# Stick-breaking attention: shared partial sum over the last two key blocks, feeding key blocks 0 and 1 in the remain matmuls

A Trainium2 kernel in raw Bass, reviewed for correctness before it was run.

## The reference

~~~python
import jax, jax.numpy as jnp
from jax import lax
import numpy as np
D_MODEL = 1024
BATCH = 1
SEQ = 512
DEPTH = 2
ATT_HEAD_DIM = 64
ATT_DIM = D_MODEL // 2
ATT_HEADS = ATT_DIM // ATT_HEAD_DIM
Q_BLOCK = 128
CONV_DIM = D_MODEL // 2
CONV_WIDTH = 3
POOL_WINDOWS = (2, 4, 8, 16)
N_POOL_GROUPS = len(POOL_WINDOWS)
POOL_DIM = D_MODEL // 2
POOL_GROUP_DIM = POOL_DIM // N_POOL_GROUPS
N_BRANCHES = 3
BRANCH_DIM = D_MODEL // 2
IN_COLS = 3 * ATT_DIM + 3 * CONV_DIM + POOL_DIM + N_BRANCHES * D_MODEL
PEER_HEADS = 8
N_KEYS = 128
N_EXPERTS = N_KEYS * N_KEYS
PEER_QUERY_DIM = 256
PEER_HALF_DIM = PEER_QUERY_DIM // 2
PEER_TOPK = 16
PEER_TOKEN_CHUNK = 128
PLE_DIM = 256
RMS_EPS = 1e-6
kernel_name = "hybrid_stickbreak_conv_pool_peer"
def rmsnorm(x, g):
    xf = x.astype(jnp.float32)
    y = xf * lax.rsqrt(jnp.mean(xf * xf, axis=-1, keepdims=True) + RMS_EPS)
    return (y * g.astype(jnp.float32)).astype(x.dtype)
def stick_breaking_attention(q, k, v):
    b, h, s, dh = q.shape
    nb = s // Q_BLOCK
    scale = dh ** -0.5
    q_blocks = q.reshape(b, h, nb, Q_BLOCK, dh).transpose(2, 0, 1, 3, 4)
    k_pos = jnp.arange(s)
    def block(args):
        blk, q_blk = args
        q_pos = blk * Q_BLOCK + jnp.arange(Q_BLOCK)
        mask = k_pos[None, :] < q_pos[:, None]
        z = jnp.einsum('bhqd,bhkd->bhqk', q_blk, k).astype(jnp.float32) * scale
        log_beta = jax.nn.log_sigmoid(z)
        log_stay = jnp.where(mask, jax.nn.log_sigmoid(-z), 0.0)
        log_remain = lax.cumsum(log_stay, axis=3, reverse=True) - log_stay
        w = jnp.where(mask, jnp.exp(log_beta + log_remain), 0.0)
        return jnp.einsum('bhqk,bhkd->bhqd', w.astype(v.dtype), v)
    out = lax.map(block, (jnp.arange(nb), q_blocks))
    return out.transpose(1, 2, 0, 3, 4).reshape(b, h, s, dh)
def causal_short_conv(u, w):
    s = u.shape[1]
    up = jnp.pad(u, ((0, 0), (CONV_WIDTH - 1, 0), (0, 0)))
    return sum(w[j] * up[:, j:j + s] for j in range(CONV_WIDTH))
def causal_pool_mixer(u, pool_w):
    s = u.shape[1]
    pos = jnp.arange(s)
    outs = []
    for gi, win in enumerate(POOL_WINDOWS):
        ug = u[..., gi * POOL_GROUP_DIM:(gi + 1) * POOL_GROUP_DIM].astype(jnp.float32)
        cs = jnp.cumsum(ug, axis=1)
        shifted = jnp.pad(cs, ((0, 0), (win, 0), (0, 0)))[:, :s]
        count = jnp.minimum(pos + 1, win).astype(jnp.float32)
        pooled = (cs - shifted) / count[None, :, None] - ug
        outs.append(jnp.einsum('bsc,cd->bsd', pooled.astype(u.dtype), pool_w[gi]))
    return jnp.concatenate(outs, axis=-1)
def peer_ffn(xn, w_query, sub_keys, expert_u, expert_v):
    b, s, d = xn.shape
    q = jnp.einsum('bsd,dn->bsn', xn, w_query).reshape(b, s, PEER_HEADS, 2, PEER_HALF_DIM)
    scores = jnp.einsum('bshpc,hpkc->bshpk', q, sub_keys).astype(jnp.float32)
    half_vals, half_idx = lax.top_k(scores, PEER_TOPK)
    cand_vals = (half_vals[..., 0, :, None] + half_vals[..., 1, None, :]).reshape(
        b, s, PEER_HEADS, PEER_TOPK * PEER_TOPK)
    cand_idx = (half_idx[..., 0, :, None] * N_KEYS + half_idx[..., 1, None, :]).reshape(
        b, s, PEER_HEADS, PEER_TOPK * PEER_TOPK)
    top_vals, top_pos = lax.top_k(cand_vals, PEER_TOPK)
    expert_idx = jnp.take_along_axis(cand_idx, top_pos, axis=-1)
    gates = jax.nn.softmax(top_vals, axis=-1)
    n_chunks = (b * s) // PEER_TOKEN_CHUNK
    n_sel = PEER_HEADS * PEER_TOPK
    xc = xn.reshape(n_chunks, PEER_TOKEN_CHUNK, d)
    ic = expert_idx.reshape(n_chunks, PEER_TOKEN_CHUNK, n_sel)
    gc = gates.reshape(n_chunks, PEER_TOKEN_CHUNK, n_sel).astype(xn.dtype)
    def chunk(args):
        x_t, i_t, g_t = args
        u = jnp.take(expert_u, i_t, axis=0)
        act = jax.nn.gelu(jnp.einsum('ted,td->te', u, x_t)) * g_t
        return jnp.einsum('te,ted->td', act, jnp.take(expert_v, i_t, axis=0))
    return lax.map(chunk, (xc, ic, gc)).reshape(b, s, d)
def setup_inputs(seed: int = 0) -> dict:
    key = jax.random.key(seed)
    ks = jax.random.split(key, 20)
    def nrm(k, shape, scale):
        return jax.random.normal(k, shape, jnp.float32) * scale
    return {
        "x": nrm(ks[0], (BATCH, SEQ, D_MODEL), 1.0),
        "p": nrm(ks[1], (DEPTH, BATCH, SEQ, PLE_DIM), 1.0),
        "norm_mix": 1.0 + nrm(ks[2], (DEPTH, D_MODEL), 0.02),
        "w_in": nrm(ks[3], (DEPTH, D_MODEL, IN_COLS), D_MODEL ** -0.5),
        "q_norm": 1.0 + nrm(ks[4], (DEPTH, ATT_HEAD_DIM), 0.02),
        "k_norm": 1.0 + nrm(ks[5], (DEPTH, ATT_HEAD_DIM), 0.02),
        "conv_w": nrm(ks[6], (DEPTH, CONV_WIDTH, CONV_DIM), CONV_WIDTH ** -0.5),
        "pool_w": nrm(ks[7], (DEPTH, N_POOL_GROUPS, POOL_GROUP_DIM, POOL_GROUP_DIM), POOL_GROUP_DIM ** -0.5),
        "pool_scale": 1.0 + nrm(ks[8], (DEPTH, POOL_DIM), 0.02),
        "w_branch": nrm(ks[9], (DEPTH, N_BRANCHES, BRANCH_DIM, D_MODEL), BRANCH_DIM ** -0.5),
        "w_out": nrm(ks[10], (DEPTH, D_MODEL, D_MODEL), D_MODEL ** -0.5),
        "norm_ffn": 1.0 + nrm(ks[11], (DEPTH, D_MODEL), 0.02),
        "w_query": nrm(ks[12], (DEPTH, D_MODEL, PEER_HEADS * PEER_QUERY_DIM), D_MODEL ** -0.5),
        "sub_keys": nrm(ks[13], (DEPTH, PEER_HEADS, 2, N_KEYS, PEER_HALF_DIM), PEER_HALF_DIM ** -0.5),
        "expert_u": nrm(ks[14], (DEPTH, N_EXPERTS, D_MODEL), D_MODEL ** -0.5),
        "expert_v": nrm(ks[15], (DEPTH, N_EXPERTS, D_MODEL), PEER_HEADS ** -0.5),
        "norm_ple": 1.0 + nrm(ks[16], (DEPTH, D_MODEL), 0.02),
        "w_ple_gate": nrm(ks[17], (DEPTH, D_MODEL, D_MODEL), D_MODEL ** -0.5),
        "w_ple_proj": nrm(ks[18], (DEPTH, PLE_DIM, D_MODEL), PLE_DIM ** -0.5),
    }
def reference(x, p, norm_mix, w_in, q_norm, k_norm, conv_w, pool_w, pool_scale, w_branch,
              w_out, norm_ffn, w_query, sub_keys, expert_u, expert_v, norm_ple,
              w_ple_gate, w_ple_proj):
    b, s, _ = x.shape
    splits = np.cumsum([ATT_DIM, ATT_DIM, ATT_DIM, CONV_DIM, CONV_DIM, CONV_DIM, POOL_DIM])
    h = x
    for i in range(DEPTH):
        xn = rmsnorm(h, norm_mix[i])
        proj = jnp.einsum('bsd,dn->bsn', xn, w_in[i])
        q, k, v, cb, cc, cu, pu, gate_logits = jnp.split(proj, splits, axis=-1)
        def heads(t):
            return t.reshape(b, s, ATT_HEADS, ATT_HEAD_DIM).transpose(0, 2, 1, 3)
        qh = rmsnorm(heads(q), q_norm[i])
        kh = rmsnorm(heads(k), k_norm[i])
        att = stick_breaking_attention(qh, kh, heads(v))
        att = att.transpose(0, 2, 1, 3).reshape(b, s, ATT_DIM)
        conv = cb * causal_short_conv(cc * cu, conv_w[i])
        pool = causal_pool_mixer(pu, pool_w[i]) * pool_scale[i]
        branches = jnp.stack([att, conv, pool], axis=2)
        branch_d = jnp.einsum('bsjc,jcd->bsjd', branches, w_branch[i])
        gates = jax.nn.sigmoid(gate_logits.reshape(b, s, N_BRANCHES, D_MODEL))
        mixed = jnp.sum(gates * branch_d, axis=2)
        h = h + jnp.einsum('bsd,de->bse', mixed, w_out[i])
        h = h + peer_ffn(rmsnorm(h, norm_ffn[i]), w_query[i], sub_keys[i], expert_u[i], expert_v[i])
        ple_gate = jax.nn.sigmoid(jnp.einsum('bsd,de->bse', rmsnorm(h, norm_ple[i]), w_ple_gate[i]))
        h = h + ple_gate * jnp.einsum('bsr,rd->bsd', p[i], w_ple_proj[i])
    return h
_drawn_inputs = setup_inputs
def setup_inputs(seed=0):
    import zlib
    import numpy as np
    out = dict(_drawn_inputs(seed))
    spreads = {}
    factors = {'q_norm': 4.365, 'k_norm': 4.07, 'pool_scale': 2.696, 'norm_ple': 32.829}
    for name, (base, spread) in spreads.items():
        noise = np.random.default_rng([zlib.crc32(name.encode()), seed]).standard_normal(out[name].shape)
        drawn = base * np.exp(spread * noise) if base else spread * noise
        out[name] = __import__('jax').numpy.asarray(drawn.astype(out[name].dtype))
    for name, factor in factors.items():
        out[name] = (out[name] * factor).astype(out[name].dtype)
    return out
~~~

## The kernel before

This version passed the check below.

Parts that the change does not touch are left out, as marked.

~~~python
import concourse.bass as bass
from concourse import mybir
from contextlib import ExitStack, contextmanager
P = 128
D, SEQ, DEPTH = 1024, 512, 2
DC = D // P
DH, SCALE_ROOT = 64, 8.0
NBLK = SEQ // P
PAIRS = 4
GROUPS = 4
NB = 3
HP, NK, TOPK = 16, 128, 16
PH = HP // 2
SLOTS = PH * TOPK
EPS = 1e-6
RING, RAW, AHEAD = 8, 4, 4
EG = 4
NG = NK // EG
MT = 3
M = MT * P
N_MIX = 0
N_GATE = N_MIX + 8 * PAIRS
N_BR = N_GATE + NB * DC
N_OUT = N_BR + NB * DC // 2
N_QRY = N_OUT + DC
N_U = N_QRY + HP
N_V = N_U + NK
N_PT = N_V + NK
N_PLE = N_PT + 4
T = N_PLE + DC
assert T % RING == 0 and N_U % RING == 4 and N_V % RING == 4
EARLY = 15
LAST_E = 2 * (EARLY - 1)
X_ODD = N_U + EARLY * EG
X_END = X_ODD + 12 * (EARLY - 1)
assert X_END + 7 * EG == N_PT and NG == 2 * EARLY + 2
TURNS = ((12, 8), (12, 19), (9, 29))
HOT_E, POOL_E, LAST_T = 36, 124, 116
EXP_TAIL = 110
V_MIX = 0
V_BR = V_MIX + 8 * PAIRS
V_OUT = V_BR + NB * DC
V_QRY = V_OUT + DC
V_ADD = V_QRY + HP
V_ALL = V_ADD + DC
X_READ = (NB + 2) * (DC - 1)
A_U = NB * DC
EARLY_PJ = 4
A_PLE = A_U + NK
A_ALL = A_PLE + DC
assert V_ALL % 4 == 0
C_GAIN = 0
C_QG = C_GAIN + DEPTH * 3 * DC
C_KG = C_QG + DEPTH
C_CW = C_KG + DEPTH
C_PS = C_CW + DEPTH * GROUPS * 3
C_WIN = C_PS + DEPTH * GROUPS
C_CNT = C_WIN + GROUPS
C_EPS = C_CNT + GROUPS * 16
C_QEPS = C_EPS + 1
NVEC = C_QEPS + 1
TB = 32
NTB = M // TB
QUADS = M // 4
HOT_END = HOT_E + QUADS * 2 // 3
HOT_PARTS = ((HOT_E, (EARLY * EG - HOT_E) // 8), (EARLY * EG, (HOT_END - EARLY * EG) // 8))
assert TB // 4 == DC and HOT_END < EXP_TAIL < LAST_T and (POOL_E - AHEAD) % 8 == 0
def quads_at(e):
    k = (e - HOT_E) % 8
    first = (e - HOT_E) // 8 * 12 + k // 2 * 3 + k % 2 * 2
    return range(first, first + 2 - k % 2)
DVE_LAYER, DVE_PAIR, DVE_TURN = 213, 14, 2
LOWEST = -3.0e38
class Steps:
    def __init__(self, eng, sem, passed):
        self.eng, self.sem, self.base, self.k, self.passed = eng, sem, 0, 0, passed
    def link(self, ins, apart=False):
        self.k += 1
        ins.then_inc(self.sem, 1)
        self.eng.wait_ge(self.sem, self.base + self.k)
        if apart:
            self.eng.sem_inc(self.passed, 1)
    @contextmanager
    def loop(self, trips, per, start=0):
        base, k = self.base, self.k
        with self.eng.Fori(start, start + trips) as i:
            self.base, self.k = i * per + (base + k - start * per), 0
            yield i
            assert self.k == per, f"steps in this loop: {self.k}"
        self.base, self.k = base, k + trips * per
def trunk_kernel(nc, xT, stream, keys, vec, out):
    f32, f32r, u32 = mybir.dt.float32, mybir.dt.float32r, mybir.dt.uint32
    ALU, ACT, AX = mybir.AluOpType, mybir.ActivationFunctionType, mybir.AxisListType
    gate_table = nc.dram_tensor("gate_table", (NTB, P, NK * TB), f32, kind="Internal").ap()
    early = nc.dram_tensor("early", (P, NK, SEQ), f32, kind="Internal").ap()
# ... lines 96 to 103 left out
    KB = 1024
# ... lines 105 to 127 left out
    sqs = sb("sqs", o_t + 36 * KB, [P, SEQ])
    rs = [sb("rs_mix", o_t + 29 * KB // 2, [P, SEQ]), sb("rs_ffn", o_t + 36 * KB + 512, [P, SEQ]), sb("rs_ple", o_t + 8 * KB, [P, SEQ])]
    rs2 = sb("rs2", o_t + 12800, [P, SEQ])
    rsT = sb("rsT", o_c + 3776, [P, NBLK])
    xn = [sb(f"xn{c}", o, [P, SEQ]) for c, o in enumerate(
        [o_r + 24 * KB + 2 * KB * c for c in range(4)] + [o_t + 32 * KB, o_t + 34 * KB, o_t + 39 * KB, o_t + 41 * KB])]
    def packed(name, off, dt=f32):
        return [sb(f"{name}{s}", off + 4 * sum(SEQ - z * P for z in range(s)), [P, SEQ - s * P], dt) for s in range(NBLK)]
    attS = [packed(f"attS{h}_", o_r + 5 * KB * h) for h in range(2)]
    attSl = [packed(f"attSl{h}_", o_r + 5 * KB * h, f32r) for h in range(2)]
    attW = [packed(f"attW{h}_", o_r + 5 * KB * h) for h in range(2)]
    attSh = [packed(f"attSh{h}_", o_r + (10 + 5 * h) * KB, f32r) for h in range(2)]
    rest = [sb(f"rest{h}", o_r + 20 * KB + 3 * KB * h, [P, 3 * P]) for h in range(2)]
    restl = [sb(f"restl{h}", o_r + 20 * KB + 3 * KB * h, [P, 3 * P], f32r) for h in range(2)]
    resth = [sb(f"resth{h}", o_r + 43 * KB // 2 + 3 * KB * h, [P, 3 * P], f32r) for h in range(2)]
    vT = sb("vT", o_t + 33 * KB // 2, [P, SEQ])
    qrs = sb("qrs", o_r + 20 * KB, [P, SEQ])
    ksq = sb("ksq", o_r + 22 * KB, [P, SEQ])
    qb = sb("qb", o_r + 24 * KB, [P, SEQ])
    kb = sb("kb", o_r + 26 * KB, [P, SEQ])
    vb = sb("vb", o_r + 28 * KB, [P, NBLK, P])
    ccb = sb("ccb", o_r + 30 * KB, [P, SEQ])
    uc = sb("uc", o_t, [P, 2 + SEQ])
    pw = sb("pw", o_t + 2112, [P, 5, 16 + SEQ])
    pfirst = sb("pfirst", o_t + 2112 + 10560, [P, 16])
    pv = sb("pv", o_r + 20 * KB, [P, SEQ])
    ph = sb("ph", o_r + 24 * KB, [P, SEQ], f32r)
    pl = sb("pl", o_r + 22 * KB, [P, SEQ], f32r)
    BR = sb("BR", o_b, [P, NB, GROUPS, SEQ])
    G3 = sb("G3", o_r, [P, NB, DC, SEQ])
    mh = sb("mh", o_r + 16 * KB, [P, DC, SEQ], f32r)
# ... lines 159 to 163 left out
    SC = sb("SC", o_t, [P, NBLK, HP, NK])
# ... lines 165 to 182 left out
    LB = sb("LB", o_r + 24 * KB, [P, 2, 4, 2, NK], f32r)
# ... lines 184 to 204 left out
    with ctx:
        banks = ctx.enter_context(nc.psum_tensor("banks", [P, 8, SEQ], f32))
# ... lines 207 to 211 left out
        def sem(name):
            return ctx.enter_context(nc.semaphore(name))
# ... lines 214 to 226 left out
        passed = sem("passed")
        sq_ready, sq_used, root_ready = sem("sq_ready"), sem("sq_used"), sem("root_ready")
        xn_ready, xh_ready, xl_ready, x_read = sem("xn_ready"), sem("xh_ready"), sem("xl_ready"), sem("x_read")
        rs_ready, rs_turned = sem("rs_ready"), sem("rs_turned")
        gate_scaled, ple_scaled, pj_out = sem("gate_scaled"), sem("ple_scaled"), sem("pj_out")
        ple_added = sem("ple_added")
        scale_ready, square_ready = sem("scale_ready"), sem("square_ready")
        qk_sq, qk_ssq, qk_root, qk_ready = sem("qk_sq"), sem("qk_ssq"), sem("qk_root"), sem("qk_ready")
        v_turned, v_ready = sem("v_turned"), sem("v_ready")
        def two(name):
            return [sem(f"{name}{h}") for h in range(2)]
        z_ready, abs_ready, ln_ready, sp_ready = two("z_ready"), two("abs_ready"), two("ln_ready"), two("sp_ready")
        sp_masked, arg_ready, w_ready, w_masked = two("sp_masked"), two("arg_ready"), two("w_ready"), two("w_masked")
        sp_hi, sp_lo, signs_ready = two("sp_hi"), two("sp_lo"), sem("signs_ready")
        rest_begun, rest_ready, rest_hi, rest_lo = two("rest_begun"), two("rest_ready"), two("rest_hi"), two("rest_lo")
        pv_ready, pv_taken = sem("pv_ready"), sem("pv_taken")
        pooled, pooled_hi, pooled_lo = sem("pooled"), sem("pooled_hi"), sem("pooled_lo")
        br_hi, br_lo, mix_ready, mix_hi, mix_lo = sem("br_hi"), sem("br_lo"), sem("mix_ready"), sem("mix_hi"), sem("mix_lo")
        sc_high = sem("sc_high")
        keys_hi, keys_lo, qh_ready, scores_out, sc_ready = sem("keys_hi"), sem("keys_lo"), sem("qh_ready"), sem("scores_out"), sem("sc_ready")
        top_ready, ex_ready, slots_ready, turned, tabs_ready = sem("top_ready"), sem("ex_ready"), sem("slots_ready"), sem("turned"), sem("tabs_ready")
        found_ready = sem("found_ready")
        hot_ready, hot_added, gates_low = sem("hot_ready"), sem("hot_added"), sem("gates_low")
        hot_used = sem("hot_used")
        staged = sem("staged")
        table_out = [sem("table_out0"), sem("table_out1")]
        gate_in = [sem("gate_in0"), sem("gate_in1")]
        early_in, early_out = [sem("early_in0"), sem("early_in1")], [sem("early_out0"), sem("early_out1")]
        a_ready, ah_ready, al_ready = sem("a_ready"), sem("ah_ready"), sem("al_ready")
        exp_ready, dve_step, pool_step = two("exp_ready"), sem("dve_step"), sem("pool_step")
        block = ctx.enter_context(nc.Block())
        def score_bank(k):
            return 6 if k == HP - 2 else 4 - k % 2 * 2
        def late_bank(m):
            return bank[(1, 0, 7, 3)[m - EARLY_PJ]]
# ... lines 262 to 295 left out
        def _(pool):
# ... lines 297 to 308 left out
            pool.affine_select(out=negtri[:, :], in_=negones[:, :], compare_op=ALU.is_ge, fill=0.0,
                               base=0, pattern=[[-1, P]], channel_multiplier=1).then_inc(const_ready, 1)
            def keep_later(buf, sb_, done):
                d = buf[sb_][:, 0:P]
                pool.affine_select(out=d, in_=d, compare_op=ALU.is_gt, fill=0.0,
                                   base=0, pattern=[[1, P]], channel_multiplier=-1).then_inc(done, 1)
            def gather_squares(o):
                pool.wait_ge(sq_ready, o * DC + 2)
                pool.tensor_tensor(sqs[:, :], sq[:, 0, :], sq[:, 1, :], ALU.add).then_inc(sq_used, 2)
                for c in range(2, DC - 1):
                    pool.wait_ge(sq_ready, o * DC + c + 1)
                    pool.wait_ge(sq_used, 2 + o * DC + c)
                    pool.tensor_tensor(sqs[:, :], sqs[:, :], sq[:, c % 2, :], ALU.add).then_inc(sq_used, 1)
            gather_squares(0)
            with pool.Fori(0, DEPTH) as l:
                with pool.Fori(0, PAIRS) as b:
                    a = l * (4 * PAIRS) + b * 4
                    for h in range(2):
                        for i, s in enumerate(reversed(range(NBLK))):
                            pool.wait_ge(sp_ready[h], a + i + 1)
                            apart(pool)
                            if s == 1:
                                pool.affine_select(out=rest[h][:, 0:P], in_=attS[h][s][:, 0:P], compare_op=ALU.is_gt, fill=0.0,
                                                   base=0, pattern=[[1, P]], channel_multiplier=-1).then_inc(rest_begun[h], 1)
                            keep_later(attS[h], s, sp_masked[h])
                    for h in range(2):
                        for i, s in enumerate(reversed(range(NBLK))):
                            pool.wait_ge(w_ready[h], a + i + 1)
                            apart(pool)
                            keep_later(attW[h], s, w_masked[h])
                gather_squares(l * 3 + 1)
                def split(k, i=0):
                    n = l * T + i * 8 + k
                    pool.wait_ge(hi_split, n + 1)
                    pool.tensor_tensor(lo[k % RING][:, :], raw[k % RAW][:, :], hi[k % RING][:, :].bitcast(f32),
                                       ALU.subtract).then_inc(lo_split, 1)
                pool.wait_ge(lo_split, RAW + l * T + N_U + AHEAD)
                apart(pool)
                with pool.Fori(0, (POOL_E - AHEAD) // 8) as c:
# ... lines 348 to 374 left out
        def _(act):
# ... lines 376 to 382 left out
            def split(l, k, i=0):
# ... lines 384 to 386 left out
                act.wait_ge(tile_done, n + 1)
                act.activation(hi[k % RING][:, 0:w], raw[k % RAW][:, 0:w], ACT.Copy).then_inc(hi_split, 1)
            def square(l, k, c):
                if k == 0:
# ... lines 391 to 397 left out
            def round_h(l, k, c):
                gain = vt[:, bass.ds(l * (3 * DC) + C_GAIN + k * DC + c, 1)]
                act.activation(xh[:, c, :], hT[:, c, :], ACT.Copy, scale=gain).then_inc(xh_ready, 1)
            def root(l, k):
                act.wait_ge(sq_used, 2 + (l * 3 + k) * DC + DC)
# ... lines 403 to 416 left out
            act.wait_ge(const_ready, 1)
            act.activation(tri_r[:, :], negtri[:, :], ACT.Copy).then_inc(signs_ready, 1)
            act.activation(ones_r[:, :], negones[:, :], ACT.Copy).then_inc(signs_ready, 1)
            with act.Fori(0, DEPTH) as l:
                root(l, 0)
                act.wait_ge(scale_ready, l + 1)
                act.activation(rs2[:, :], rs[0][:, :], ACT.Square).then_inc(square_ready, 1)
                with act.Fori(0, PAIRS) as b:
# ... lines 425 to 438 left out
                    split(l, 6, b)
                    a = l * (4 * PAIRS) + b * 4
                    def decay(h):
                        for i, s in enumerate(in_turn):
                            act.wait_ge(abs_ready[h], a + i + 1)
                            act.activation(attS[h][s][:, :], attS[h][s][:, :], ACT.Exp, scale=-1.0)\
                               .then_inc(exp_ready[h], 1)
                    def logs(h):
                        for i, s in enumerate(reversed(range(NBLK))):
                            act.wait_ge(exp_ready[h], a + (1, 3, 3, 4)[i])
                            act.activation(attS[h][s][:, :], attS[h][s][:, :], ACT.Ln, bias=1.0)\
                               .then_inc(ln_ready[h], 1)
                    def high_sums(h):
                        for i, s in enumerate(reversed(range(NBLK))):
                            act.wait_ge(sp_masked[h], a + i + 1)
                            act.activation(attSh[h][s][:, :], attS[h][s][:, :], ACT.Copy).then_inc(sp_hi[h], 1)
                        act.wait_ge(rest_begun[h], l * PAIRS + b + 1)
                        act.wait_ge(rest_ready[h], l * PAIRS + b + 1)
                        act.activation(resth[h][:, :], rest[h][:, :], ACT.Copy).then_inc(rest_hi[h], 1)
                    def weights(h):
                        act.wait_ge(arg_ready[h], l * PAIRS + b + 1)
                        for s in reversed(range(NBLK)):
                            act.activation(attW[h][s][:, :], att[h][s], ACT.Exp).then_inc(w_ready[h], 1)
                    decay(0)
                    logs(0)
                    decay(1)
                    high_sums(0)
                    logs(1)
                    high_sums(1)
                    split(l, 7, b)
                    weights(0)
                    split(l, 8, b)
                    weights(1)
                    act.wait_ge(pooled, l * PAIRS + b + 1)
                    act.activation(ph[:, :], pv[:, :], ACT.Copy).then_inc(pooled_hi, 1)
                    split(l, 9, b)
                    split(l, 10, b)
# ... lines 476 to 489 left out
                for c in range(GROUPS):
                    act.wait_ge(x_read, l * X_READ + (NB - 1) * (DC - 1) + c + 1)
                    act.activation(brh[:, 0, c, :], BR[:, 0, c, :], ACT.Copy).then_inc(br_hi, 1)
                squash(NB - 1, DC - 1)
                split(l, N_GATE + DC - 1 + AHEAD, NB - 1)
                for j in range(NB):
# ... lines 496 to 499 left out
                    for c in range(GROUPS if j else 0):
                        act.activation(brh[:, j % 2, c, :], BR[:, j, c, :], ACT.Copy).then_inc(br_hi, 1)
                    if j > 0:
                        for k in range(DC // 2):
                            split(l, N_BR + (j - 1) * (DC // 2) + k + AHEAD)
                for m in range(DC):
                    if m % 2 == 0:
                        split(l, N_BR + DC + m // 2 + AHEAD)
                    act.wait_ge(mix_ready, l * DC + m + 1)
                    act.activation(mh[:, m, :], G3[:, 0, m, :], ACT.Copy).then_inc(mix_hi, 1)
                for m in range(DC):
                    split(l, N_OUT + m + AHEAD)
# ... lines 512 to 517 left out
                act.wait_ge(keys_in, l * 16 + 16)
                act.activation(keyhl[:, :, 0, :], keyraw[:, :, :], ACT.Copy).then_inc(keys_hi, 1)
                def take_scores(l, k):
                    act.wait_ge(scores_out, l * HP + k + 1)
# ... lines 522 to 525 left out
                def round_xn(c):
                    act.wait_ge(xn_ready, l * DC + c + 1)
                    if c < DC - 1:
                        act.wait_ge(x_read, l * X_READ + NB * (DC - 1) + c + 1)
                    act.activation(xh[:, c, :], xn[c][:, :], ACT.Copy).then_inc(xh_ready, 1)
                for k in range(HP):
                    if k == HP - 1:
                        for c in range(DC - 2):
                            round_xn(c)
                    act.wait_ge(tile_done, RING + l * T + N_QRY + k + 1)
                    act.activation(qh[:, k % 2, :], bank[k % 2][:, :], ACT.Copy).then_inc(qh_ready, 1)
                    if k == HP - 1:
                        round_xn(DC - 2)
# ... lines 539 to 560 left out
                def exponents(c):
                    act.wait_ge(top_ready, l * NBLK + c + 1)
                    act.activation(ex[:, :, :], ex[:, :, :], ACT.Exp, scale=rsT[:, c:c + 1]).then_inc(ex_ready, 1)
                for e in range(HOT_E):
# ... lines 565 to 594 left out
                def high(g, u):
                    act.wait_ge(a_ready, l * NG + g + 1)
                    act.activation(ah[:, u, :, :], af[:, :, :], ACT.Copy).then_inc(ah_ready, 1)
                for e in range(LAST_T, NK):
                    dense_gelu(N_U + e, e)
# ... lines 600 to 609 left out
                apart(act)
                def period(i, z, prep=True, ahead=True):
                    k0 = N_V + z * EG + AHEAD
                    split(l, k0, i)
# ... lines 614 to 628 left out
                for m in range(MT):
                    act.activation(vout[:, m, 0:SEQ], bank[m * 2][:, :], ACT.Copy).then_inc(vout_left, 1)
                def take_pj(m):
                    act.wait_ge(v_out, l * EARLY_PJ + m + 1)
                    act.activation(pj[:, m, :], bank[6 + m % 2][:, :], ACT.Copy).then_inc(pj_out, 1)
                def added(c):
                    act.wait_ge(dve_evac, 4 + l * V_ALL + V_ADD + c + 1)
# ... lines 636 to 679 left out
        def _(dve):
# ... lines 681 to 690 left out
            def split(l, k, i=0):
# ... lines 692 to 694 left out
                dve.tensor_tensor(lo[k % RING][:, 0:w], raw[k % RAW][:, 0:w],
                                  hi[k % RING][:, 0:w].bitcast(f32), ALU.subtract).then_inc(lo_split, 1)
            def inverse(l, k):
                dve.wait_ge(root_ready, l * 3 + k + 1)
                ins = dve.reciprocal(rs[k][:, :], rs[k][:, :])
                link(ins)
            def low_h(l, k, c, n):
                gain = vt[:, bass.ds(l * (3 * DC) + C_GAIN + k * DC + c, 1)]
                dve.wait_ge(xh_ready, n + c + 1)
                dve.scalar_tensor_tensor(xl[:, c, :], hT[:, c, :], gain, xh[:, c, :].bitcast(f32),
                                         ALU.mult, ALU.subtract).then_inc(xl_ready, 1)
            dve.wait_ge(vec_in, 16)
            dve.wait_ge(const_ready, 1)
# ... lines 708 to 715 left out
            with steps.loop(DEPTH, DVE_LAYER) as l:
# ... lines 717 to 720 left out
                with steps.loop(PAIRS, DVE_PAIR) as b:
# ... lines 722 to 729 left out
                    dve.tensor_tensor(kb[:, :], bank[1][:, :], rs[0][:, :], ALU.mult).then_inc(dve_evac, 1)
                    dve.wait_ge(qk_root, s1 * 2 + 1)
                    link(dve.reciprocal(qrs[:, :], qrs[:, :]))
                    dve.scalar_tensor_tensor(qb[:, :], qb[:, :], vt[:, bass.ds(l + C_QG, 1)], qrs[:, :],
                                             ALU.mult, ALU.mult).then_inc(qk_ready, 1)
                    dve.wait_ge(tile_done, n0 + 3)
                    dve.tensor_tensor(vT[:, :], bank[4][:, :], rs[0][:, :], ALU.mult).then_inc(dve_evac, 1)
                    dve.wait_ge(qk_root, s1 * 2 + 2)
                    link(dve.reciprocal(ksq[:, :], ksq[:, :]))
                    dve.scalar_tensor_tensor(kb[:, :], kb[:, :], vt[:, bass.ds(l + C_KG, 1)], ksq[:, :],
                                             ALU.mult, ALU.mult).then_inc(qk_ready, 1)
                    split(l, 5, b)
                    a = s1 * 4
                    def magnitudes(h):
                        for n, s in zip((2, 2, 3, 4), in_turn):
                            dve.wait_ge(z_ready[h], a + n)
                            dve.tensor_scalar(attS[h][s][:, :].bitcast(u32), att[h][s].bitcast(u32),
                                              0x7FFFFFFF, None, ALU.bitwise_and).then_inc(abs_ready[h], 1)
                    def softplus(h):
                        for i, s in enumerate(reversed(range(NBLK))):
                            dve.wait_ge(ln_ready[h], a + i + 1)
                            dve.scalar_tensor_tensor(attS[h][s][:, :], att[h][s], 0.0,
                                                     attS[h][s][:, :], ALU.max, ALU.add).then_inc(sp_ready[h], 1)
                    def add_rests(h):
                        dve.wait_ge(sp_masked[h], a + 3)
                        link(dve.tensor_tensor(rest[h][:, P:], attS[h][1][:, P:], attS[h][2][:, :], ALU.add))
                        dve.tensor_tensor(rest[h][:, 2 * P:], rest[h][:, 2 * P:], attS[h][3][:, :], ALU.add)\
                           .then_inc(rest_ready[h], 1)
                    def low_sums(h):
                        for i, s in enumerate(reversed(range(NBLK))):
                            dve.wait_ge(sp_hi[h], a + i + 1)
                            dve.tensor_tensor(attSl[h][s][:, :], attS[h][s][:, :],
                                              attSh[h][s][:, :].bitcast(f32), ALU.subtract).then_inc(sp_lo[h], 1)
                        dve.wait_ge(rest_hi[h], s1 + 1)
                        dve.tensor_tensor(restl[h][:, :], rest[h][:, :], resth[h][:, :].bitcast(f32),
                                          ALU.subtract).then_inc(rest_lo[h], 1)
                    def pool_tokens():
                        taken(4)
                        for w in range(GROUPS):
                            link(dve.tensor_tensor(pw[:, w + 1, 16:], pw[:, w, 16:], pw[:, w, 16 - (1 << w):16 + SEQ - (1 << w)],
                                                   ALU.add))
                        total = pw[:, bass.ds(b + 1, 1), :].rearrange("p a t -> p (a t)")
                        dve.wait_ge(arg_ready[0], s1 + 1)
                        link(dve.scalar_tensor_tensor(pv[:, :], total[:, 16:], vt[:, bass.ds(b + C_WIN, 1)], pw[:, 0, 16:],
                                                      ALU.mult, ALU.subtract))
                        link(dve.tensor_tensor(pfirst[:, :], total[:, 16:32], vt[:, bass.ds(b * 16 + C_CNT, 16)], ALU.mult))
                        dve.tensor_tensor(pv[:, 0:16], pfirst[:, :], pw[:, 0, 16:32], ALU.subtract).then_inc(pooled, 1)
                    magnitudes(0)
                    magnitudes(1)
# ... lines 779 to 791 left out
                    pool_tokens()
                    dve.wait_ge(v_turned, s1 + 1)
                    dve.tensor_copy(vb[:, :, :].rearrange("p s c -> p (s c)"), bank[2][:, :]).then_inc(v_ready, 1)
                    split(l, 8, b)
                    dve.wait_ge(pooled_hi, s1 + 1)
                    dve.tensor_tensor(pl[:, :], pv[:, :], ph[:, :].bitcast(f32), ALU.subtract).then_inc(pooled_lo, 1)
                    taken(5)
                    dve.wait_ge(tile_done, n0 + 6)
# ... lines 800 to 810 left out
                    dve.tensor_tensor(y, bank[1][:, :], y, ALU.mult).then_inc(dve_evac, 1)
                    dve.wait_ge(pv_ready, s1 + 1)
                    dve.tensor_copy(BR[:, 0, bass.ds(b, 1), :].rearrange("p a t -> p (a t)"), bank[2][:, :])\
                       .then_inc(pv_taken, 1)
# ... lines 815 to 832 left out
                def mixed_low(m):
                    dve.wait_ge(mix_hi, l * DC + m + 1)
                    dve.tensor_tensor(ml[:, m, :], G3[:, 0, m, :], mh[:, m, :].bitcast(f32), ALU.subtract).then_inc(mix_lo, 1)
                for m in range(DC - 1):
                    scale_gate(NB - 1, m)
# ... lines 838 to 842 left out
                for j in range(NB):
                    for m in range(DC):
# ... lines 845 to 856 left out
                        if j:
# ... lines 858 to 861 left out
                            else:
                                add.then_inc(mix_ready, 1)
                                if m:
                                    mixed_low(m - 1)
                mixed_low(DC - 1)
                for m in range(DC):
                    dve.wait_ge(tile_done, RING + l * T + N_OUT + m + 1)
                    dve.tensor_tensor(hT[:, m, :], hT[:, m, :], bank[m % 2][:, :], ALU.add).then_inc(dve_evac, 1)
                    if m < DC - 1:
                        split(l, N_OUT + m + AHEAD)
                    low_h(l, 1, m, l * (4 * DC) + DC)
                split(l, N_OUT + DC - 1 + AHEAD)
                dve.wait_ge(keys_hi, l + 1)
                dve.tensor_tensor(keyhl[:, :, 1, :], keyraw[:, :, :], keyhl[:, :, 0, :].bitcast(f32), ALU.subtract).then_inc(keys_lo, 1)
                def low_xn(c):
                    dve.wait_ge(xh_ready, l * (4 * DC) + 2 * DC + c + 1)
                    dve.tensor_tensor(xl[:, c, :], xn[c][:, :], xh[:, c, :].bitcast(f32), ALU.subtract).then_inc(xl_ready, 1)
                def take_scores(k):
                    dve.wait_ge(sc_high, l * HP + k + 1)
# ... lines 881 to 916 left out
                def select(c):
# ... lines 918 to 947 left out
                    for z, eq in ((0, eqi), (1, eqj)):
# ... lines 949 to 952 left out
                        link(dve.tensor_reduce(slot3[:, z, :, :], eq[:, :, :, :], AX.X, ALU.add))
                    dve.wait_ge(ex_ready, l * NBLK + c + 1)
                    link(dve.tensor_reduce(ssum[:, 0, :], ex[:, :, :], AX.X, ALU.add))
                    link(dve.reciprocal(ssum[:, 1, :], ssum[:, 0, :]))
# ... lines 957 to 968 left out
                def one_hots(n):
# ... lines 970 to 972 left out
                    dve.tensor_tensor(found[:, u, :, :, :], iota[:, :].unsqueeze(1).unsqueeze(1).to_broadcast(two),
                                      tabs[:, 0:2, cut].unsqueeze(3).to_broadcast(two), ALU.is_equal).then_inc(found_ready, 1)
                    if n >= 2:
                        add_low(n - 2)
# ... lines 977 to 981 left out
                def add_low(n):
                    t, q = n // DC, n % DC
                    dve.wait_ge(staged, l * QUADS + (n + 1))
                    cells = stage[t % 2][:, :, q * 4:q * 4 + 4]
                    dve.tensor_tensor(cells, cells, hot_pair[n % 2][:, 0], ALU.add).then_inc(hot_added, 1)
                for n in range(QUADS):
                    one_hots(n)
# ... lines 989 to 1019 left out
                def begin(g, u, turn):
                    dve.wait_ge(al_ready, l * NG + g)
                    gated(g, u, turn)
                def period(i, z, prep=True, opens=False, taken=False):
                    k0 = N_V + z * EG + AHEAD
                    g = i * 2 + z + 1
# ... lines 1026 to 1039 left out
                    for r in range(4):
# ... lines 1041 to 1044 left out
                        dve.scalar_tensor_tensor(acc[:, :], vrow[r][:, :], aval[:, z, r:r + 1], acc[:, :],
                                                 ALU.mult, ALU.add).then_inc(axpy_done, 1)
                        if not opens and not taken:
                            split(l, k0 + r, i)
# ... lines 1049 to 1071 left out
                def add_values(c):
                    dve.wait_ge(turned_back, l * DC + c + 1)
                    dve.tensor_tensor(hT[:, c, :], hT[:, c, :], bank[2 * c % 6 + c // 3 % 2][:, :], ALU.add).then_inc(dve_evac, 1)
                def low_value(c):
                    low_h(l, 2, c, l * (4 * DC) + 3 * DC)
# ... lines 1077 to 1098 left out
                for m in range(DC):
# ... lines 1100 to 1108 left out
                    link(dve.tensor_tensor(pj[:, m, :], pj[:, m, :] if m < EARLY_PJ else late_bank(m)[:, :], ge[:, m % 2, :], ALU.mult))
                    dve.tensor_tensor(hT[:, m, :], hT[:, m, :], pj[:, m, :], ALU.add).then_inc(ple_added, 1)
                    if m < DC - 2:
                        split(l, N_PLE + m + AHEAD)
# ... lines 1113 to 1117 left out
        def _(pe):
# ... lines 1119 to 1122 left out
            def three(out_ap, w, mov_h, mov_l, first, last):
# ... lines 1124 to 1126 left out
                return ins
            def dense(l, k, out_ap, mov, i=0, after=None, half=None, late=None, signal=False):
                if half != 1:
                    pe.wait_ge(lo_split, RAW + l * T + i * 8 + k + 1)
# ... lines 1131 to 1140 left out
            def last_sums(o):
# ... lines 1142 to 1144 left out
                pe.matmul(bank[6][:, :], ones[:, :], sq[:, 1, :], start=False, stop=True,
                          skip_group_check=True).then_inc(sq_used, 1)
            with pe.Fori(0, DEPTH) as l:
                def pair(b, first):
# ... lines 1149 to 1151 left out
                        pe.wait_ge(dve_evac, v0 + 4 + n)
                    def mix(k, to, half=None):
                        opening = first and k == 0
                        dense(l, k, bank[to][:, :], (xh, xl), b, (xl_ready, l * (4 * DC)) if opening else None, half,
                              late=l * 3 if opening else None)
                    def ssq(z):
                        pe.wait_ge(qk_sq, s1 * 2 + z + 1)
                        pe.matmul(bank[2 + z][:, :], headones[:, :], ksq[:, :], start=True, stop=True).then_inc(qk_ssq, 1)
                    def score(h, s, opens):
                        r = h * DH
                        pe.matmul(att[h][s], kb[r:r + DH, s * P:(s + 1) * P], qb[r:r + DH, s * P:SEQ],
                                  start=opens, stop=True, skip_group_check=True).then_inc(z_ready[h], 1)
                    def remain(h):
                        for i, s in enumerate(reversed(range(NBLK))):
                            pe.wait_ge(sp_lo[h], s1 * 4 + i + 1)
                            for j in range(s, NBLK if s else 1):
                                for part in (attSh, attSl):
                                    ins = pe.matmul(att[h][s][:, (j - s) * P:], (tri_r if j == s else ones_r)[:, :],
                                                    part[h][j][:, :], start=False, stop=True, skip_group_check=True)
                        pe.wait_ge(rest_lo[h], s1 + 1)
                        for part in (resth, restl):
                            ins = pe.matmul(att[h][0][:, P:], ones_r[:, :], part[h][:, :], start=False, stop=True,
                                            skip_group_check=True)
                        ins.then_inc(arg_ready[h], 1)
                    def weigh_both():
                        for h in range(2):
                            pe.wait_ge(w_masked[h], s1 * 4 + 4)
                        for s in range(NBLK):
                            for h in range(2):
                                r = h * DH
                                ins = pe.matmul(bank[2][r:r + DH, s * P:SEQ], vb[:, s, r:r + DH], attW[h][s][:, :],
                                                start=s == 0, stop=s == NBLK - 1, skip_group_check=True)
                        return ins
                    taken(-2)
                    mix(0, 0)
                    taken(0)
                    mix(1, 1)
                    pe.wait_ge(pv_taken, s1 + 1)
                    if not first:
                        ssq(0)
# ... lines 1192 to 1200 left out
                    taken(3)
                    pe.wait_ge(qk_ready, s1 * 2 + 2)
                    for s in in_turn:
                        for h in range(2):
# ... lines 1205 to 1209 left out
                    remain(1)
                    pe.wait_ge(w_ready[0], s1 * 4 + 4)
                    for s in range(NBLK):
                        ins = pe.transpose(bank[2][:, s * P:(s + 1) * P], vT[:, s * P:(s + 1) * P], ident[:, :])
                    ins.then_inc(v_turned, 1)
                    taken(5)
                    mix(6, 1)
                    pe.wait_ge(v_ready, s1 + 1)
                    weigh_both().then_inc(pv_ready, 1)
                    pe.wait_ge(pooled_lo, s1 + 1)
                    pe.wait_ge(lo_split, RAW + l * T + b * 8 + 8)
                    three(bank[3][:, :], (7, 0), ph[:, :], pl[:, :], True, True).then_inc(tile_done, 1)
                pair(0, True)
                with pe.Fori(1, PAIRS) as b:
# ... lines 1224 to 1228 left out
                for j in range(NB):
                    for m in range(DC):
# ... lines 1231 to 1234 left out
                        for c in range(GROUPS):
                            if m == 0:
                                pe.wait_ge(br_lo, (l * NB + j) * GROUPS + c + 1)
                            ins = three(bank[m % 2][:, :], (k % RING, (m % 2 * GROUPS + c) * P), brh[:, j % 2, c, :],
                                        brl[:, j % 2, c, :], c == 0, c == GROUPS - 1)
                        ins.then_inc(tile_done if m % 2 else half_out, 1)
                for m in range(DC):
                    pe.wait_ge(dve_evac, 4 + l * V_ALL + V_OUT + m - 1)
# ... lines 1243 to 1307 left out
                experts(LAST_T, NK - LAST_T)
                def values(i, z, first=False, last=False):
                    pe.wait_ge(al_ready, l * NG + i * 2 + z + 1)
                    for k in range(EG):
# ... lines 1312 to 1409 left out
def kernel(**inputs):
# ... lines 1411 to 1432 left out
    aps = [nc.dram_tensor(f"in_{k}", v.shape, mybir.dt.from_np(v.dtype), kind="ExternalInput").ap() for k, v in ins.items()]
    out = nc.dram_tensor("out_0", (P, DC, SEQ), mybir.dt.float32, kind="ExternalOutput").ap()
# ... lines 1435 to 1439 left out
~~~

## The change

The change forms the sum of the masked softplus values of key blocks 2 and 3 once per head, in a new buffer `late`. It splits that sum into high and low float32r parts and adds it to the arguments of key block 1 with one pair of ones matmuls, in place of four per-block matmuls. `rest`, the sum used by key block 0, is then built from `late` in one addition. The new buffers reuse the space of `kb` and `vb`, and a `late_ready` self-wait replaces the one linked DVE step in `add_rests`.

~~~diff
--- before.py
+++ after.py
@@ -68,9 +68,9 @@
 def quads_at(e):
     k = (e - HOT_E) % 8
     first = (e - HOT_E) // 8 * 12 + k // 2 * 3 + k % 2 * 2
     return range(first, first + 2 - k % 2)
-DVE_LAYER, DVE_PAIR, DVE_TURN = 213, 14, 2
+DVE_LAYER, DVE_PAIR, DVE_TURN = 205, 12, 2
 LOWEST = -3.0e38
 class Steps:
     def __init__(self, eng, sem, passed):
         self.eng, self.sem, self.base, self.k, self.passed = eng, sem, 0, 0, passed
@@ -139,8 +139,11 @@
     attSh = [packed(f"attSh{h}_", o_r + (10 + 5 * h) * KB, f32r) for h in range(2)]
     rest = [sb(f"rest{h}", o_r + 20 * KB + 3 * KB * h, [P, 3 * P]) for h in range(2)]
     restl = [sb(f"restl{h}", o_r + 20 * KB + 3 * KB * h, [P, 3 * P], f32r) for h in range(2)]
     resth = [sb(f"resth{h}", o_r + 43 * KB // 2 + 3 * KB * h, [P, 3 * P], f32r) for h in range(2)]
+    late = [sb(f"late{h}", o_r + 26 * KB + 2 * KB * h, [P, 2 * P]) for h in range(2)]
+    latel = [sb(f"latel{h}", o_r + 26 * KB + 2 * KB * h, [P, 2 * P], f32r) for h in range(2)]
+    lateh = [sb(f"lateh{h}", o_r + 27 * KB + 2 * KB * h, [P, 2 * P], f32r) for h in range(2)]
     vT = sb("vT", o_t + 33 * KB // 2, [P, SEQ])
     qrs = sb("qrs", o_r + 20 * KB, [P, SEQ])
     ksq = sb("ksq", o_r + 22 * KB, [P, SEQ])
     qb = sb("qb", o_r + 24 * KB, [P, SEQ])
@@ -238,8 +241,9 @@
         z_ready, abs_ready, ln_ready, sp_ready = two("z_ready"), two("abs_ready"), two("ln_ready"), two("sp_ready")
         sp_masked, arg_ready, w_ready, w_masked = two("sp_masked"), two("arg_ready"), two("w_ready"), two("w_masked")
         sp_hi, sp_lo, signs_ready = two("sp_hi"), two("sp_lo"), sem("signs_ready")
         rest_begun, rest_ready, rest_hi, rest_lo = two("rest_begun"), two("rest_ready"), two("rest_hi"), two("rest_lo")
+        late_begun, late_ready, late_hi, late_lo = two("late_begun"), two("late_ready"), two("late_hi"), two("late_lo")
         pv_ready, pv_taken = sem("pv_ready"), sem("pv_taken")
         pooled, pooled_hi, pooled_lo = sem("pooled"), sem("pooled_hi"), sem("pooled_lo")
         br_hi, br_lo, mix_ready, mix_hi, mix_lo = sem("br_hi"), sem("br_lo"), sem("mix_ready"), sem("mix_hi"), sem("mix_lo")
         sc_high = sem("sc_high")
@@ -326,11 +330,12 @@
                     for h in range(2):
                         for i, s in enumerate(reversed(range(NBLK))):
                             pool.wait_ge(sp_ready[h], a + i + 1)
                             apart(pool)
-                            if s == 1:
-                                pool.affine_select(out=rest[h][:, 0:P], in_=attS[h][s][:, 0:P], compare_op=ALU.is_gt, fill=0.0,
-                                                   base=0, pattern=[[1, P]], channel_multiplier=-1).then_inc(rest_begun[h], 1)
+                            if s in (1, 2):
+                                first_block, begun = (rest[h], rest_begun[h]) if s == 1 else (late[h], late_begun[h])
+                                pool.affine_select(out=first_block[:, 0:P], in_=attS[h][s][:, 0:P], compare_op=ALU.is_gt, fill=0.0,
+                                                   base=0, pattern=[[1, P]], channel_multiplier=-1).then_inc(begun, 1)
                             keep_later(attS[h], s, sp_masked[h])
                     for h in range(2):
                         for i, s in enumerate(reversed(range(NBLK))):
                             pool.wait_ge(w_ready[h], a + i + 1)
@@ -451,8 +456,11 @@
                     def high_sums(h):
                         for i, s in enumerate(reversed(range(NBLK))):
                             act.wait_ge(sp_masked[h], a + i + 1)
                             act.activation(attSh[h][s][:, :], attS[h][s][:, :], ACT.Copy).then_inc(sp_hi[h], 1)
+                        act.wait_ge(late_begun[h], l * PAIRS + b + 1)
+                        act.wait_ge(late_ready[h], l * PAIRS + b + 1)
+                        act.activation(lateh[h][:, :], late[h][:, :], ACT.Copy).then_inc(late_hi[h], 1)
                         act.wait_ge(rest_begun[h], l * PAIRS + b + 1)
                         act.wait_ge(rest_ready[h], l * PAIRS + b + 1)
                         act.activation(resth[h][:, :], rest[h][:, :], ACT.Copy).then_inc(rest_hi[h], 1)
                     def weights(h):
@@ -751,16 +759,19 @@
                             dve.scalar_tensor_tensor(attS[h][s][:, :], att[h][s], 0.0,
                                                      attS[h][s][:, :], ALU.max, ALU.add).then_inc(sp_ready[h], 1)
                     def add_rests(h):
                         dve.wait_ge(sp_masked[h], a + 3)
-                        link(dve.tensor_tensor(rest[h][:, P:], attS[h][1][:, P:], attS[h][2][:, :], ALU.add))
-                        dve.tensor_tensor(rest[h][:, 2 * P:], rest[h][:, 2 * P:], attS[h][3][:, :], ALU.add)\
-                           .then_inc(rest_ready[h], 1)
+                        dve.tensor_tensor(late[h][:, P:], attS[h][2][:, P:], attS[h][3][:, :], ALU.add).then_inc(late_ready[h], 1)
+                        dve.wait_ge(late_ready[h], s1 + 1)
+                        dve.tensor_tensor(rest[h][:, P:], attS[h][1][:, P:], late[h][:, :], ALU.add).then_inc(rest_ready[h], 1)
                     def low_sums(h):
                         for i, s in enumerate(reversed(range(NBLK))):
                             dve.wait_ge(sp_hi[h], a + i + 1)
                             dve.tensor_tensor(attSl[h][s][:, :], attS[h][s][:, :],
                                               attSh[h][s][:, :].bitcast(f32), ALU.subtract).then_inc(sp_lo[h], 1)
+                        dve.wait_ge(late_hi[h], s1 + 1)
+                        dve.tensor_tensor(latel[h][:, :], late[h][:, :], lateh[h][:, :].bitcast(f32),
+                                          ALU.subtract).then_inc(late_lo[h], 1)
                         dve.wait_ge(rest_hi[h], s1 + 1)
                         dve.tensor_tensor(restl[h][:, :], rest[h][:, :], resth[h][:, :].bitcast(f32),
                                           ALU.subtract).then_inc(rest_lo[h], 1)
                     def pool_tokens():
@@ -1163,12 +1174,15 @@
                                   start=opens, stop=True, skip_group_check=True).then_inc(z_ready[h], 1)
                     def remain(h):
                         for i, s in enumerate(reversed(range(NBLK))):
                             pe.wait_ge(sp_lo[h], s1 * 4 + i + 1)
-                            for j in range(s, NBLK if s else 1):
+                            for j in range(s, NBLK if s > 1 else s + 1):
                                 for part in (attSh, attSl):
                                     ins = pe.matmul(att[h][s][:, (j - s) * P:], (tri_r if j == s else ones_r)[:, :],
                                                     part[h][j][:, :], start=False, stop=True, skip_group_check=True)
+                        pe.wait_ge(late_lo[h], s1 + 1)
+                        for part in (lateh, latel):
+                            pe.matmul(att[h][1][:, P:], ones_r[:, :], part[h][:, :], start=False, stop=True, skip_group_check=True)
                         pe.wait_ge(rest_lo[h], s1 + 1)
                         for part in (resth, restl):
                             ins = pe.matmul(att[h][0][:, P:], ones_r[:, :], part[h][:, :], start=False, stop=True,
                                             skip_group_check=True)
~~~

## The check

The check is the build for the chip, then a run in the instruction-level simulator with its race detector on. The run must end, and the outputs must be finite and agree with the reference within bounds. The ways it can end:

A. it passes
B. a data race: two accesses to the same memory (SBUF, PSUM or DRAM) that nothing orders, a PSUM bank conflict among them
C. a semaphore race: a wait that different increments can meet, or an increment or clear that is not ordered with a wait and can change what the wait sees
D. deadlock or hang: instructions wait on each other for ever, whether the build finds the cycle, the simulator stops, or the run times out
E. NaN or inf turns up in an output or on the way
F. wrong values: finite, but they differ from the reference by more than the check allows
G. a read of memory that was never written or still holds another tile's data, or an access out of bounds
H. the build refuses the kernel: no space, an operand or instruction that the hardware rules do not allow, or a check of the builder such as low-precision accumulation
I. the chip stops the program with an error

## The review, before the run

**Algebra and shapes.** `late` covers query blocks 2 and 3. Its first 128 columns are the masked diagonal of `attS[2]`, and the rest is `attS[2][:, P:] + attS[3]`. `rest[:, P:]` becomes `attS[1][:, P:] + late`, which equals the old three-term sum.

In `remain`, `range(s, NBLK if s > 1 else s + 1)` gives 3; 2,3; 1; 0. The missing j=2 and j=3 terms of s=1 come from `late` into `att[h][1][:, P:]`. That slice has 256 columns, as do `lateh` and `latel`. The old j=2 matmuls wrote the same slice with `start=False`, so the accumulation state does not change. The high/low split follows `resth`/`restl`, so dtypes and precision are safe.

**Step counts.** Each `add_rests` loses one link and is called for two heads, so `DVE_PAIR` goes 14 to 12. Over four pairs, `DVE_LAYER` goes 213 to 205. Both match.

**Overlay on `kb`.** `late0` occupies 26–27 KB and `lateh0` 27–28 KB, which together are `kb`.
- The first overwrite is Pool's s=2 select, after `sp_ready[0]` reaches a+2.
- Before any softplus, DVE has run `magnitudes(0)` and `magnitudes(1)`, which wait for `z_ready` a+4 on both heads. All eight score matmuls have therefore read `kb`.
- The next pair's `kb` write follows a later PE tile, hence follows `remain(0)`.

**Overlay on `vb`.** `late1` and `lateh1` occupy 28–30 KB.
- The previous pair's `weigh_both` precedes this pair's scores on PE, so it precedes `sp_ready[1]`.
- DVE rewrites `vb` after `v_turned`, which is signalled by transposes that follow `remain(1)` on PE. The kernel already relies on PE completion order: only the last matmul carries `arg_ready`.
- `ccb` starts at 30 KB and `ph` ends at 26 KB, so neither overlaps.

**Initialisation.** Pool writes `late[:, 0:P]` and DVE writes the rest. ACT waits for both `late_begun` and `late_ready` before `lateh`. `rest` is still fully covered.

**In-place use.** `latel` overwrites `late` after `late_hi`. DVE's own earlier read of `late` is a same-engine write-after-read, like the existing `attSl` over `attS`. Pool's select from `attS[2]` followed by `keep_later` repeats the s=1 pattern.

**Semaphores.** Each of the eight new semaphores rises once per pair, against waits of `s1 + 1` or `l * PAIRS + b + 1`. Each has one producer. The next increment lies behind the chain late_ready, late_hi, late_lo, PE, next pair.

**Deadlock.** No new cycle appears. The self-wait on `late_ready` follows its own increment.

**PSUM.** The extra matmuls write `att[h][1]` before `arg_ready[h]`, which gates ACT's `weights`. DVE's earlier reads of that head are already ordered through `sp_lo`. No new engine enters the bank.

**Least trusted place.** In `add_rests`, `dve.tensor_tensor(rest[h][:, P:], attS[h][1][:, P:], late[h][:, :], ALU.add)` reads `late[:, 0:P]`, which Pool wrote, without waiting for `late_begun[h]`. The only order is `dve.wait_ge(sp_masked[h], a + 3)`.
- Pool runs the s=2 late select, then `keep_later` for s=2 (a+2), then the s=1 select, then `keep_later` for s=1 (a+3). The awaited increment comes from a later instruction of the same queue.
- The Trainium skill's GPSIMD Engine Reference says an instruction completes when all eight cores have finished and their writes have landed. Each core takes instructions in order, so completing a later one covers the earlier write.
- The staleness warned of there concerns a Pool instruction starting early, not a consumer on another engine waiting for completion.
- The passing version already reads `sp_masked` as an ordered count: a+1 must mean block 3. That needs in-order completion on Pool.
- Against this, ACT's explicit `rest_begun` wait would be redundant under the same rule. A detector that ties each write only to its own increment would report a race here.

In-order completion is the better-supported reading, so the place holds, with a real remainder of doubt.

Chances: A 0.67, B 0.23, C 0.02, D 0.02, E 0.01, F 0.02, G 0.01, H 0.02, I 0.00.

Forecast: A

## The result

The version failed with a data race.

~~~text
RaceCondition: Single-core race (core 0)
WRITE(attSl0_1_109) without proper synchronization with prior op READ(attS0_1_101) which is DVE instruction #40, but this WRITE is only synchronized with DVE instructions through #39.
Prior Instruction I-6620 : DVE TensorTensor wait:S[late_ready0]>=R[DVE_tmp_6617] out=[dt.float32@rest0_132_set+128:[[384, 128], [1, 256]]] in=[dt.float32@attS0_1_101_set+128:[[384, 128], [1, 256]], dt.float32@late0_138_set:[[256, 128], [1, 256]]] op=AluOpType.add  update:S[rest_ready0]++1
Current Instruction I-6626 : DVE TensorTensor wait:S[sp_hi0]>=R[DVE_tmp_6585] out=[dt.float32r@attSl0_1_109_set:[[384, 128], [1, 384]]] in=[dt.float32@attS0_1_101_set:[[384, 128], [1, 384]], dt.float32@attSh0_1_125_set:[[384, 128], [1, 384]]] op=AluOpType.subtract  update:S[sp_lo0]++1
~~~

## The repair

A later version passed the same check. Against the failing version:

~~~diff
--- before.py
+++ after.py
@@ -757,18 +757,19 @@
                         for i, s in enumerate(reversed(range(NBLK))):
                             dve.wait_ge(ln_ready[h], a + i + 1)
                             dve.scalar_tensor_tensor(attS[h][s][:, :], att[h][s], 0.0,
                                                      attS[h][s][:, :], ALU.max, ALU.add).then_inc(sp_ready[h], 1)
                     def add_rests(h):
                         dve.wait_ge(sp_masked[h], a + 3)
                         dve.tensor_tensor(late[h][:, P:], attS[h][2][:, P:], attS[h][3][:, :], ALU.add).then_inc(late_ready[h], 1)
                         dve.wait_ge(late_ready[h], s1 + 1)
                         dve.tensor_tensor(rest[h][:, P:], attS[h][1][:, P:], late[h][:, :], ALU.add).then_inc(rest_ready[h], 1)
+                        dve.wait_ge(rest_ready[h], s1 + 1)
                     def low_sums(h):
                         for i, s in enumerate(reversed(range(NBLK))):
                             dve.wait_ge(sp_hi[h], a + i + 1)
                             dve.tensor_tensor(attSl[h][s][:, :], attS[h][s][:, :],
                                               attSh[h][s][:, :].bitcast(f32), ALU.subtract).then_inc(sp_lo[h], 1)
                         dve.wait_ge(late_hi[h], s1 + 1)
                         dve.tensor_tensor(latel[h][:, :], late[h][:, :], lateh[h][:, :].bitcast(f32),
                                           ALU.subtract).then_inc(late_lo[h], 1)
                         dve.wait_ge(rest_hi[h], s1 + 1)
~~~

## Why

**What moved.** In the version before, the add that read `attS[h][1]` was wrapped in `link`:

`link(dve.tensor_tensor(rest[h][:, P:], attS[h][1][:, P:], attS[h][2][:, :], ALU.add))`

`Steps.link` increments a semaphore on completion and makes the engine wait for it. DVE therefore went on only when the reads of `attS[h][1]` and `attS[h][2]` were over.

The change removes that link and swaps the two adds. The first add now reads `attS[h][2]` and `attS[h][3]`, and `dve.wait_ge(late_ready[h], s1 + 1)` waits for it. The second add reads `attS[h][1]`:

`dve.tensor_tensor(rest[h][:, P:], attS[h][1][:, P:], late[h][:, :], ALU.add).then_inc(rest_ready[h], 1)`

No printed DVE line waits for this one before `low_sums` writes `attSl[h][1]`. The read of `attS[h][1]` has gone from the waited add to the unwaited one.

**Where it collides.** `attSl[h]` is `packed` at the same offset as `attS[h]`. In `low_sums`, the subtraction for s=1 writes `attSl[h][1]` over those bytes. It waits only for `sp_hi[h]` to reach `a + 3`, because s=1 is i=2.

That count says nothing about the rest add. ACT raises it in `high_sums` after waiting for `sp_masked[h]` at `a + 3`, the same value that lets DVE begin `add_rests`. ACT's `act.wait_ge(rest_ready[h], l * PAIRS + b + 1)` comes after all four `sp_hi` copies, so an `sp_hi` count of `a + 3` can arrive while the rest add is still reading.

**The message.** I-6620 is the rest add: it waits on `late_ready0`, reads `attS0_1_101_set+128` and increments `rest_ready0`. I-6626 is the subtraction that writes `attSl0_1_109`. The detector counts the read as DVE instruction #40 and finds the write ordered only through #39. By code order #39 is the late add, the last one DVE waited for.

**The repair.** It adds one line at the end of `add_rests`:

`dve.wait_ge(rest_ready[h], s1 + 1)`

The only printed increment of `rest_ready[h]` is on the rest add, once per pair and head. The value `s1 + 1` therefore means that this pair's add has completed, and every later DVE instruction comes after its reads. This is real ordering, not a way of hiding the access. It is a plain wait and not a `link`, so `DVE_PAIR` stays 12 and `DVE_LAYER` stays 205.

The same line also orders a second overlay. The rest add reads `late[h]`, and `latel[h]` overwrites it after `late_hi[h]`, which depends on `late_begun` and `late_ready` but not on `rest_ready`. Whether the detector would have reported that pair alone was not run.

**What is not involved.** The other lines of the change need no correction: the repaired version passes with the new `remain` ranges, the `late` matmuls, the placement over `kb` and `vb`, and Pool's `late_begun` select as they were. It also passes without a DVE wait on `late_begun[h]`.

**Not settled.** The old second add read `attS[h][3]` with no printed wait for its completion before `attSl[h][3]` was written, yet that version passed. Lines left out between the calls may order it, or the detector may judge that pair differently; the evidence does not say.

## On a chip

Harm on a chip looks unlikely, but this was not run. The Trainium skill's PSUM page calls the VectorE queue strict FIFO, and its VectorE page reports stale data between two instructions only for a read after a write, removed by one intervening DVE op; here the subtractions for s=3 and s=2 lie between the read and the overwrite. No skill page measures a write after a read between two instructions on this engine, so the safety rests on inference.

## The review in hindsight

The step nearest to the fault, though it speaks of `late` and not of the reported `attS[h][1]`, is "DVE's own earlier read of `late` is a same-engine write-after-read, like the existing `attSl` over `attS`." It took program order on one engine as enough, on the strength of an existing pattern. That precedent was not examined: in the old code the reads of `attS[h][1]` and `attS[h][2]` were closed by the `link` that the change deletes.

The review met that deletion only as arithmetic: "Each `add_rests` loses one link and is called for two heads, so `DVE_PAIR` goes 14 to 12." It did not ask which reads the link had been closing. The diff shows `attS[h][1][:, P:]` moving into an add whose completion nothing in `add_rests` waits for. `high_sums` shows the `sp_hi` copies ahead of the `rest_ready` wait, and `low_sums` shows the overwrite gated by `sp_hi` alone.

The 0.23 given to B rested on another place, Pool's write to `late[:, 0:P]`. The rest add made that read and was reported only for `attS0_1`, and the repair passes without touching it. The checks of step counts, overlays, matmul ranges and semaphore totals agree with the repaired version passing.

## What to carry to other kernels

When a change removes or moves a completion wait, list every read that the wait used to close, not only the result it made available. For each one, find the next write over those bytes, including through an alias of another dtype. Program order on one engine did not satisfy this race detector for the write after a read reported here. A semaphore raised by another engine helps only if its increment is itself ordered after the reading instruction's completion.
